# A change to a kernel

A Trainium2 kernel in raw Bass. Each change is traced through the code before it is run; then its result is given, and at the end why.

## The inputs

From the reference program:

~~~python
D_MODEL = 1024
BATCH = 1
SEQ = 2048
DEPTH = 1
CHUNK = 64
N_META = 16
HEAD_DIM = 64
A_HEADS = 8
A_KV_HEADS = 2
A_WINDOW = 128
A_WINDOW_CHUNKS = A_WINDOW // CHUNK
B_HEADS = 8
B_KV_RANK = 128
IDX_HEADS = 8
IDX_DIM = 64
TOPK_MAX = 256
B_Q_BLOCK = 64
D_FF = -(-8 * D_MODEL // (3 * 256)) * 256
DEEPNORM_ALPHA = (2 * DEPTH) ** 0.25
DEEPNORM_BETA = (8 * DEPTH) ** -0.25
A_Q = A_HEADS * HEAD_DIM
A_KV = A_KV_HEADS * HEAD_DIM
B_Q = B_HEADS * HEAD_DIM
IN_COLS = (A_Q, A_KV, A_KV, B_Q, B_KV_RANK, IDX_HEADS * IDX_DIM, IDX_DIM, IDX_HEADS, 2 * D_MODEL)
IN_WIDTH = sum(IN_COLS)
kernel_name = "hybrid_swa_sink_dsa_gated_deepnorm"
_drawn_inputs = setup_inputs
def setup_inputs(seed: int = 0) -> dict:
    key = jax.random.key(seed)
    ks = jax.random.split(key, 24)
    def nrm(k, shape, scale):
        return jax.random.normal(k, shape, jnp.float32) * scale
    beta = DEEPNORM_BETA
    return {
        "x": nrm(ks[0], (BATCH, SEQ, D_MODEL), 1.0),
        "meta_tokens": nrm(ks[1], (N_META, D_MODEL), 1.0),
        "ln0_g": 1.0 + nrm(ks[2], (D_MODEL,), 0.02),
        "ln0_b": nrm(ks[3], (D_MODEL,), 0.02),
        "w_in": nrm(ks[4], (DEPTH, D_MODEL, IN_WIDTH), D_MODEL ** -0.5),
        "b_gate": nrm(ks[5], (DEPTH, 2 * D_MODEL), 0.02),
        "kv_norm_g": 1.0 + nrm(ks[6], (DEPTH, B_KV_RANK), 0.02),
        "w_uk": nrm(ks[7], (DEPTH, B_HEADS, B_KV_RANK, HEAD_DIM), B_KV_RANK ** -0.5),
        "w_uv": nrm(ks[8], (DEPTH, B_HEADS, B_KV_RANK, HEAD_DIM), B_KV_RANK ** -0.5),
        "k_idx_g": 1.0 + nrm(ks[9], (DEPTH, IDX_DIM), 0.02),
        "k_idx_b": nrm(ks[10], (DEPTH, IDX_DIM), 0.02),
        "sinks": nrm(ks[11], (DEPTH, A_HEADS), 0.5),
        "w_o_a": nrm(ks[12], (DEPTH, A_Q, D_MODEL), A_Q ** -0.5 * beta),
        "w_o_b": nrm(ks[13], (DEPTH, B_Q, D_MODEL), B_Q ** -0.5 * beta),
        "w_out": nrm(ks[14], (DEPTH, D_MODEL, D_MODEL), D_MODEL ** -0.5 * beta),
        "ln1_g": 1.0 + nrm(ks[15], (DEPTH, D_MODEL), 0.02),
        "ln1_b": nrm(ks[16], (DEPTH, D_MODEL), 0.02),
        "w_ff_gate": nrm(ks[17], (DEPTH, D_MODEL, D_FF), D_MODEL ** -0.5),
        "w_ff_up": nrm(ks[18], (DEPTH, D_MODEL, D_FF), D_MODEL ** -0.5),
        "w_ff_down": nrm(ks[19], (DEPTH, D_FF, D_MODEL), D_FF ** -0.5 * beta),
        "ln2_g": 1.0 + nrm(ks[20], (DEPTH, D_MODEL), 0.02),
        "ln2_b": nrm(ks[21], (DEPTH, D_MODEL), 0.02),
    }
def setup_inputs(seed=0):
    import zlib
    import numpy as np
    out = dict(_drawn_inputs(seed))
    spreads = {}
    factors = {'meta_tokens': 8.0,
     'b_gate': 8.0,
     'kv_norm_g': 8.0,
     'k_idx_g': 5.134,
     'k_idx_b': 6.364,
     'sinks': 8.0,
     'ln1_g': 2.748,
     'ln1_b': 2.729,
     'ln2_g': 2.953,
     'ln2_b': 2.749}
    for name, (base, spread) in spreads.items():
        noise = np.random.default_rng([zlib.crc32(name.encode()), seed]).standard_normal(out[name].shape)
        drawn = base * np.exp(spread * noise) if base else spread * noise
        out[name] = __import__('jax').numpy.asarray(drawn.astype(out[name].dtype))
    for name, factor in factors.items():
        out[name] = (out[name] * factor).astype(out[name].dtype)
    return out
~~~

## The kernel

This version passes the check below. Parts that the changes do not touch are left out, as marked.

~~~python
from contextlib import ExitStack
import concourse.bass as bass
from concourse import mybir
ALU = mybir.AluOpType
ACT = mybir.ActivationFunctionType
AX = mybir.AxisListType.X
F32 = mybir.dt.float32
F32R = mybir.dt.float32r
I32 = mybir.dt.int32
BF16 = mybir.dt.bfloat16
P = 128
D = 1024
KT = D // P
SEQ = 2048
# ... lines 15 to 17 left out
HEADS = 8
# ... lines 19 to 22 left out
GROUP = 512
NG = SEQ // GROUP
TPG = GROUP // P
ALPHA = 2.0 ** 0.25
PAD = CHUNK
LP = L + PAD
BIG = 1e37
MARK = -3e38
R_QA, R_KA, R_VA, R_QB, R_CB, R_QI, R_KI, R_WI, R_GATE = 0, 512, 640, 768, 1280, 1408, 1920, 1984, 2048
SPLIT_CHUNKS = 16
GATE_COL = 1992
# ... lines 34 to 43 left out
PT = 4
# ... lines 45 to 52 left out
CELL, NPASS, RING, LEAD = 4 * GROUP, 2, 4, 3
def f32(ap):
    return ap.bitcast(F32)
class Scope(ExitStack):
    def __init__(self, nc, tag):
        super().__init__()
# ... lines 59 to 64 stand in the diff
        self.all_sems.append(self.enter_context(self.nc.semaphore(f"{self.tag}_{name}")))
        return self.all_sems[-1]
    def sems(self, name, n=2):
        return [self.sem(f"{name}{i}") for i in range(n)]
# ... lines 69 to 83 left out
def unit_order():
    many, left = len(OTHERS), len(LEFT)
    units = [(c, NG - 1, k) for k, c in enumerate(LEFT)]
    units += [(c, g, left + k) for k, c in enumerate(OTHERS[:many - 2]) for g in (2, 3)]
    units += [(OTHERS[k], g, left + k) for g in (2, 3) for k in (many - 2, many - 1)]
    half = len(units)
    return units + [(c, g, left + many + k) for k, c in enumerate(OTHERS) for g in (0, 1)], LEFT + 2 * OTHERS, half
# ... lines 91 to 117 left out
LAST_OF_LOAD = {k: max(u for u, x in enumerate(UNITS) if x[2] == k) for k in range(len(LOADS))}
# ... lines 119 to 126 left out
def project_and_select(nc, x, meta_tokens, ln0_g, ln0_b, w_in, b_gate, kv_norm_g, k_idx_g, k_idx_b, h0, proj, v_nat, h_kept, c_kept, dist_kept, late_score, w_uk, wuk_t):
    c_nat_kept, c_hi_kept, c_lo_kept = c_kept
    with Scope(nc, "pj") as s:
        h_hi, h_lo = [s.sb(f"h_hi{u}", [P, KT, GROUP], F32R) for u in range(2)], [s.sb(f"h_lo{u}", [P, KT, GROUP], F32R) for u in range(2)]
        ident = s.sb("ident", [P, P])
        raw = [s.sb(f"raw{u}", [P, KT, P]) for u in range(2)]
        first_hi, first_lo = s.sb("first_hi", [P, KT, P], F32R), s.sb("first_lo", [P, KT, P], F32R)
        id_ready = s.sem("id_ready")
        first_loaded = s.sems("first_loaded")
        of_units = (s.sems("w_loaded"), s.sem("hi_ready"), s.sem("lo_ready"), s.sem("acc_ready"), s.sem("acc_copied"), s.sems("stored", 3), s.sems("h_loaded"),
                    s.sem("g_loaded"), s.sem("key_loaded"), s.sem("nat_ready"), s.sem("square_ready"), s.sem("var_ready"), s.sem("rstd_ready"),
                    s.sem("norm_ready"), s.sem("back_ready"), s.sem("key_hi"), s.sem("key_lo"), s.sem("v_stored"), s.sems("n_stored"), s.sems("c_stored"))
        of_search = (s.sem("iota_ready"), s.sem("scale_ready"), s.sem("wi_loaded"), s.sem("wi_ready"), s.sem("widx_ready"), s.sem("qi_loaded"), s.sem("qi_hi"), s.sem("qi_lo"),
                     s.sem("idx_ready"), s.sem("rel_ready"), s.sem("rel_free"), s.sem("idx_done"), s.sems("count_ready"), s.sems("sign_ready"),
                     s.sems("cand_ready"), s.sems("kth_ready"), s.sem("fix_ready"), s.sem("fix_counted"), s.sem("dist_ready"), s.sem("dist_stored"))
        def columns(chunk):
            first = chunk * P if chunk < SPLIT_CHUNKS else chunk * P - (R_GATE - GATE_COL)
            return w_in[0].rearrange("(k p) c -> p k c", p=P)[:, :, first:first + P]
        with Scope(nc, "ln") as a:
# ... lines 146 to 157 left out
            half_ln = a.sb("half", [P, 1])
# ... lines 159 to 164 left out
            x_loaded, w_loaded = a.sems("x_loaded"), a.sems("w_loaded", len(FIRST_CHUNKS))
            var_ready, rstd_ready, centered, scaled, h_ready = a.sem("var_ready"), a.sem("rstd_ready"), a.sem("centered"), a.sem("scaled"), a.sem("h_ready")
            h_stored = a.sems("h_stored", 3)
            turned_ready, hi_ready, lo_ready = a.sem("turned_ready"), a.sem("hi_ready"), a.sem("lo_ready")
            held_hi_ready, held_lo_ready = a.sem("held_hi_ready"), a.sems("held_lo_ready")
            acc_ready, acc_copied = a.sem("acc_ready"), a.sem("acc_copied")
            part_stored, kept_stored = a.sems("part_stored", 3), a.sems("kept_stored")
# ... lines 172 to 191 left out
            with nc.Block() as block:
                @block.sync
                def _(sp):
# ... lines 195 to 246 left out
                def _(pool):
# ... lines 248 to 273 left out
                def _(dve):
# ... lines 275 to 310 left out
                def _(pe):
# ... lines 312 to 329 left out
                    def sums(k):
                        of = operands(k)
# ... lines 332 to 334 left out
                    def sums_with_meta(k):
                        of, of_meta = operands(k), operands(k + 1)
# ... lines 337 to 350 left out
                def _(act):
# ... lines 352 to 394 left out
            done_with = a.all_sems
        with Scope(nc, "se") as a:
            w_hi, w_lo = [first_hi, a.sb("w_hi", [P, KT, P], F32R)], [first_lo, a.sb("w_lo", [P, KT, P], F32R)]
# ... lines 398 to 414 left out
            score = late_score
# ... lines 416 to 427 left out
            half = a.sb("half", [P, 2])
# ... lines 429 to 435 left out
            KEY_TILES = [(j, min(P, L - j)) for j in range(0, L, P)]
# ... lines 437 to 469 left out
            with nc.Block() as block:
                @block.sync
                def _(sp):
# ... lines 473 to 478 left out
                    def load_keys(j):
                        first, n = KEY_TILES[j]
# ... lines 481 to 509 left out
                    def store_keys(j):
                        first, n = KEY_TILES[j]
# ... lines 512 to 514 left out
                    def store_natural(j):
                        first, n = KEY_TILES[j]
# ... lines 517 to 569 left out
                def _(pool):
# ... lines 571 to 575 left out
                    def low_part(k, quarters=range(4)):
                        for e in quarters:
                            if e == 0:
                                pool.wait_ge(hi_ready, k + 1)
                            of = slice(2 * e, 2 * e + 2)
# ... lines 581 to 717 left out
                def _(pe):
# ... lines 719 to 796 left out
                def _(act):
# ... lines 798 to 823 left out
                    def high_keys(j):
                        first, n = KEY_TILES[j]
# ... lines 826 to 909 left out
                def _(dve):
                    def normalize(j):
                        n, of = KEY_TILES[j][1], nat_of(j)
# ... lines 913 to 934 left out
                    def low_keys(j):
                        first, n = KEY_TILES[j]
# ... lines 937 to 1092 left out
                    def part_a(n, half):
# ... lines 1094 to 1096 left out
                        elif q:
# ... lines 1098 to 1109 left out
                    for n in range(FIRST_STEP, LAST_STEP + 1):
# ... lines 1111 to 1132 left out
                        if n == -15:
                            dve.wait_ge(widx_ready, 2)
                            first_pair()
# ... lines 1136 to 1142 stand in the diff
        c_nat = s.sb("c_nat", [P, 17 * P])
        wuv = s.sb("wuv", [P, HEADS, DH])
# ... lines 1145 to 1151 stand in the diff
        c_hi = s.sb("c_hi", [P, L], F32R)
        slope, neg_slope, inv_slope = s.sb("slope", [P, HEADS]), s.sb("neg_slope", [P, HEADS]), s.sb("inv_slope", [P, HEADS])
# ... lines 1154 to 1180 left out
        id_ready, const_ready, w_loaded, c_loaded = s.sem("id_ready"), s.sem("const_ready"), s.sem("w_loaded"), s.sems("c_loaded")
        iota_ready, iota_used = s.sem("iota_ready"), s.sem("iota_used")
        qa_loaded, qb_loaded, v_loaded, dist_loaded = s.sem("qa_loaded"), s.sem("qb_loaded"), s.sem("v_loaded"), s.sems("dist_loaded")
        q_scaled = s.sem("q_scaled")
        count_ready, sign_ready, cand_ready, kth_ready = s.sems("count_ready"), s.sems("sign_ready"), s.sems("cand_ready"), s.sems("kth_ready")
        fix_ready, fix_counted = s.sem("fix_ready"), s.sem("fix_counted")
        log_ready, log_free, u_ready, p_ready = s.sem("log_ready"), s.sem("log_free"), s.sem("u_ready"), s.sem("p_ready")
        turn_ready, turn_free, pt_free = s.sems("turn_ready"), s.sems("turn_free"), s.sems("pt_free", PT)
# ... lines 1189 to 1191 left out
        stats_a, exp_a, raw_ready, o_ready, out_ready, attn_stored = s.sem("stats_a"), s.sem("exp_a"), s.sem("raw_ready"), s.sem("o_ready"), s.sem("out_ready"), s.sem("attn_stored")
# ... lines 1193 to 1195 left out
        def transposed_in(n):
# ... lines 1197 to 1199 left out
            first, second = latents[:cut], latents[cut:]
            if h in (2, 4) and t:
                first = first + [("out", t - 1, h // 2 - 1)]
            if h >= 4:
                second = second + [("window", t, h - 4)]
            return first, second
# ... lines 1206 to 1247 left out
        with nc.Block() as block:
            @block.sync
            def _(sp):
                cols = slice(PAD + META, PAD + META + P)
                sp.dma_start(qb[:, :, :], proj[R_QB:R_QB + 512, cols].rearrange("(j p) c -> p j c", p=P)).then_inc(qb_loaded, 16)
                sp.dma_start(wuv[:, :, :], w_uv[0].rearrange("h r d -> r h d")).then_inc(w_loaded, 16)
                sp.dma_start(sink_u[:, :], sinks.to_broadcast([P, HEADS])).then_inc(w_loaded, 16)
                for half in range(2):
                    sp.dma_start(k_win[half * DH:half * DH + DH, :, 0:META],
                                 proj[R_KA:R_KA + P, PAD:PAD + META].rearrange("(k d) c -> d k c", d=DH)).then_inc(w_loaded, 16)
                sp.dma_start(v_win[0:META, 0, :], v_nat[PAD:PAD + META, :]).then_inc(w_loaded, 16)
                first = width(1)
                for a, b in ((0, first), (first, L)):
# ... lines 1261 to 1265 left out
                def load_distances(t):
                    if t >= 2:
                        sp.wait_ge(log_free, log_at["log", HEADS * (t - 1) - 1, len(blocks(t - 2)) - 1] + 1)
                    sp.dma_start(dist[t % 2][:, 0:width(t)], dist_kept[t, :, 0:width(t)]).then_inc(dist_loaded[t % 2], 16)
                def load_qb(t):
                    sp.wait_ge(misc_ready, misc_at["absorbed", t - 1, 1] + 1)
                    cols = slice(t * P + PAD + META, t * P + PAD + META + P)
                    sp.dma_start(qb[:, :, :], proj[R_QB:R_QB + 512, cols].rearrange("(j p) c -> p j c", p=P)).then_inc(qb_loaded, 16)
                def load_window(t):
                    if t:
                        sp.wait_ge(stats_a, t)
                    cols = slice(t * P + PAD + META, t * P + PAD + META + P)
                    w0 = t * P + META
                    sp.dma_start(qa[:, :, :], proj[R_QA:R_QA + 512, cols].rearrange("(j p) c -> p j c", p=P)).then_inc(qa_loaded, 16)
                    for half in range(2):
                        sp.dma_start(k_win[half * DH:half * DH + DH, :, META:WA],
                                     proj[R_KA:R_KA + P, w0:w0 + WIN].rearrange("(k d) c -> d k c", d=DH)).then_inc(qa_loaded, 16)
                def load_values(t):
# ... lines 1284 to 1286 left out
                    sp.dma_start(v_win[META:WH, 0, :], v_nat[w0:w0 + WH - META, :]).then_inc(v_loaded, 16)
                    sp.dma_start(v_win[:, 1, :], v_nat[w0 + WH - META:w0 + WH - META + WH, :]).then_inc(v_loaded, 16)
                def store(branch, t):
                    sp.wait_ge(out_ready, 2 * t + branch + 1)
                    sp.dma_start(attn[branch * 512:branch * 512 + 512, t * P:t * P + P].rearrange("(j p) c -> p j c", p=P),
                                 o_t[branch][:, :, :]).then_inc(attn_stored, 16)
# ... lines 1293 to 1296 left out
                for t in range(TILES - 1):
                    if t == 1:
                        for sem in done_with:
# ... lines 1300 to 1303 left out
                    load_window(t + 1)
                    if t:
# ... lines 1306 to 1311 stand in the diff
                store(1, TILES - 1)
                sp.wait_ge(attn_stored, 32 * TILES)
            @block.gpsimd
            def _(pool):
# ... lines 1316 to 1456 left out
            def _(pe):
# ... lines 1458 to 1507 left out
                def weigh(item):
                    u, k = turn_at[item]
                    v, _ = pt_at[item]
# ... lines 1511 to 1598 left out
            def _(act):
# ... lines 1600 to 1707 left out
            def _(dve):
# ... lines 1709 to 1863 left out
                for n in range(STEPS):
# ... lines 1865 to 1878 left out
                        window_statistics(t)
                    if h in (3, 4) and t + 1 < TILES:
# ... lines 1881 to 1887 stand in the diff
        resid_all = s.sb("resid", [P, 2 * TPG, D])
        sum1 = s.sb("sum1", [P, 2, GROUP])
        snap = s.sb("snap", [P, 4, GROUP])
# ... lines 1891 to 1907 stand in the diff
        def both(pair):
            return pair[:, :, :, :].rearrange("p e k c -> p (e k) c")
# ... lines 1910 to 1912 left out
        w_hi, w_lo = [[w_all[:, e, u * D:u * D + D] for u in range(2)] for e in range(2)]
        gates = [gates_all[:, 2 * u:2 * u + 2, :] for u in range(2)]
        fstage = resid_all[:, 2:4, :].rearrange("p a (b c) -> p (a b) c", c=GROUP)
# ... lines 1916 to 1932 stand in the diff
        mix_ready, mix_hi_ready, mix_lo_ready = s.sem("mix_ready"), s.sem("mix_hi_ready"), s.sem("mix_lo_ready")
        pair_free = s.sems("pair_free", TPG)
# ... lines 1935 to 1937 left out
        job_loaded, job_done, job_stored = s.sems("job_loaded"), s.sem("job_done"), s.sems("job_stored")
        h_loaded, h_hi_ready, h_lo_ready = s.sems("h_loaded"), s.sem("h_hi_ready"), s.sem("h_lo_ready")
        raw_loaded, sum_ready, f_hi_ready, f_lo_ready = s.sems("raw_loaded", 3), s.sems("sum_ready"), s.sem("f_hi_ready"), s.sem("f_lo_ready")
        product_ready, snapped, corner_ready, silu_ready, feat_ready = (s.sem("product_ready"), s.sem("snapped"), s.sem("corner_ready"),
                                                                        s.sem("silu_ready"), s.sem("feat_ready"))
        feat_stored = s.sems("feat_stored", 3)
        fsum_ready, fsum_stored = s.sem("fsum_ready"), s.sems("fsum_stored", 4)
        fq_loaded, b_loaded, resid_loaded = s.sems("fq_loaded", 5), s.sems("b_loaded", RING), s.sems("resid_loaded")
# ... lines 1946 to 1948 left out
        h2_ready, out_stored = s.sem("h2_ready"), outer.all_sems
        def use1(g, b):
# ... lines 1951 to 1959 stand in the diff
            a = n - 1
            return a if g and 0 <= a < TPG else None
        order = []
        for g in range(NG):
            for n in range(KT):
                order.append((n % 2, ("mix", g, n)))
                if turned_behind(g, n) is not None:
                    order.append((2 + turned_behind(g, n) % 2, ("turn", g - 1, turned_behind(g, n))))
# ... lines 1968 to 1970 left out
        for a in range(TPG):
            for i, item in enumerate(x for p, x in order if p == a):
                pair_at[item] = (a, i)
        FREED = [sum(p == a for p, _ in order) for a in range(TPG)]
        LAST_TURNS = {5 + 2 * a: a for a in range(TPG)}
        NQ, NI = len(PRODUCTS), FT // 2
        after = NI * (NQ - 1)
        NORMS = {after + k: (0, 0, a) for a, k in enumerate((1, 4, 8, 12))} | {after + k: (0, 1, a) for a, k in enumerate((16, 20, 24, 28))}
        NORMS |= {after + NI * NQ + k: (1, 0, a) for a, k in enumerate((1, 4, 6, 8))}
        HALF_STATS = {after + NI * NQ + k: a for a, k in enumerate((2, 5, 7, 9))}
        PER_IT = 2 * NQ
        F_STEPS, D_STEPS = NPASS * NI * PER_IT, NPASS * NQ * NI
        Z, X, W = 0, 2, 4
# ... lines 1984 to 1995 left out
        def f_operand(it, q, m):
            b = raw_f[(2 * it + m) % 3]
# ... lines 1998 to 2001 left out
        def h_source(p, q, e):
            ks = slice(2 * e, 2 * e + 2)
            late = slice(4 + 2 * e, 6 + 2 * e)
            return {"A11": h1_turned_d[2 * p][:, ks, :], "A12": h1_turned_d[2 * p][:, late, :], "S2": comb[p, 3][:, ks, :], "S1": comb[p, 0][:, ks, :],
                    "S3": comb[p, 2][:, ks, :], "A22": comb[p, 1][:, ks, :], "S4": h1_turned_d[2 * p + 1][:, late, :]}[PRODUCTS[q]]
        def b_source(q, k):
            even, odd = w_down[2 * k * P:2 * k * P + P, :], w_down[2 * k * P + P:2 * k * P + 2 * P, :]
            return {"A11": even[:, 0:GROUP], "A12": odd[:, 0:GROUP], "S2": down_comb[3][:, k, :], "S1": down_comb[0][:, k, :], "S3": down_comb[2][:, k, :],
                    "S4": odd[:, GROUP:D], "A22": down_comb[1][:, k, :]}[DOWN[q]]
# ... lines 2011 to 2014 left out
        def of_step(d):
            return d // NI // NQ, d // NI % NQ, d % NI
# ... lines 2017 to 2026 stand in the diff
                        sp.wait_ge(gates_used[u], 4 * g + n // 2)
                    if g == NG - 1:
                        sp.wait_ge(job_stored[1], 16)
                    for b in range(2):
                        row = n * P + R_GATE + b * D
                        sp.dma_start(gates[u][:, b, :], proj[row:row + P, g * GROUP + PAD + META:(g + 1) * GROUP + PAD + META]).then_inc(gates_loaded[u], 16)
                def load_w_out(g, c):
                    u = c % 2
                    if c >= 2:
                        sp.wait_ge(lo_ready[u], use1(g, KT + c))
                    elif g:
                        sp.wait_ge(lo_ready[u], use1(g - 1, 2 * KT - 2 + c) + 1)
                    sp.dma_start(raw[u], w_out[c * P:c * P + P, :]).then_inc(w_loaded[u], 16)
# ... lines 2040 to 2043 left out
                def load_job(i):
                    kind, p, k = JOBS[i]
                    dst = job_m[i % 2] if i < TPG else job_f
# ... lines 2047 to 2058 left out
                    for u in range(2):
                        if kind == "h":
                            src = h1_turned_d[2 * p + u].rearrange("p (b k) c -> p b k c", b=2)[:, :, k, :]
                        else:
                            src = w_down[2 * k * P:2 * k * P + 2 * P, u * GROUP:u * GROUP + GROUP].rearrange("(b p) c -> p b c", p=P)
                        sp.dma_start(dst[:, 2 * u:2 * u + 2, :], src).then_inc(job_loaded[i % 2], 16)
                def store_job(i):
                    kind, p, k = JOBS[i]
                    src = job_m[i % 2] if i < TPG else job_f
                    to = comb[p] if kind == "h" else down_comb
                    sp.wait_ge(job_done, i + 1)
                    sp.dma_start(to[:, :, k, :].rearrange("t p c -> p t c"), src).then_inc(job_stored[i % 2], 16)
# ... lines 2071 to 2081 left out
                    sp.dma_start(hstage[e], h_source(p, q, e)).then_inc(h_loaded[e], 16)
                def load_raw(j):
                    it, m = divmod(j, 2)
# ... lines 2085 to 2092 stand in the diff
                    c = it % NI * 2 * P
                    sp.dma_start(raw_f[j % 3], (w_up if m else w_gate).rearrange("(k p) c -> p k c", p=P)[:, :, c:c + 2 * P]).then_inc(raw_loaded[j % 3], 16)
                def store_feature(it, at, c):
# ... lines 2096 to 2111 left out
                def load_b(d):
                    p, q, k = of_step(d)
                    if d >= RING:
                        sp.wait_ge(b_lo_ready, d - RING + 1)
# ... lines 2116 to 2119 left out
                    sp.dma_start(b_raw[:, d % RING, :], b_source(q, k)).then_inc(b_loaded[d % RING], 16)
                def load_resid_tile(a):
                    sp.wait_ge(out_stored[a], 16)
# ... lines 2123 to 2136 stand in the diff
                            load_gates(g, n - 1)
                            load_gates(g, n)
                        if n in (2, 4):
# ... lines 2140 to 2160 left out
                for step in range(F_STEPS):
# ... lines 2162 to 2188 left out
                    if it == NPASS * NI - 1:
# ... lines 2190 to 2195 left out
                        if r == 8:
                            for d in range(RING):
                                load_b(d)
                sp.wait_ge(product_ready, F_STEPS)
                for d in range(D_STEPS):
                    p, q, k = of_step(d)
                    n = NQ * p + q
                    if d + RING < D_STEPS:
                        load_b(d + RING)
# ... lines 2205 to 2222 left out
            def _(pool):
                pool.memset(half[:, :], -0.5)
                make_identity(nc, pool, ident, const_ready)
                pool.drain()
                def low_part(g, b):
# ... lines 2228 to 2236 stand in the diff
                    pool.wait_ge(mix_hi_ready, KT * g + n + 1)
                    pool.tensor_tensor(mix_lo[:, n, :], mixed[n % 2], f32(mix_hi[:, n, :]), ALU.subtract).then_inc(mix_lo_ready, 1)
# ... lines 2239 to 2254 left out
                def low_weight(step):
                    it, q, m = split_step(step)
                    pool.wait_ge(f_hi_ready, step + 1)
                    pool.tensor_tensor(ring[:, step % RING, 1, :].rearrange("p (k c) -> p k c", c=P), f_operand(it, q, m),
                                       f32(ring[:, step % RING, 0, :]).rearrange("p (k c) -> p k c", c=P), ALU.subtract).then_inc(f_lo_ready, 1)
                def low_b(d):
                    pool.wait_ge(b_hi_ready, d + 1)
                    pool.tensor_tensor(ring[:, d % RING, 1, :], b_raw[:, d % RING, :], f32(ring[:, d % RING, 0, :]), ALU.subtract).then_inc(b_lo_ready, 1)
# ... lines 2263 to 2267 left out
                for g in range(NG):
# ... lines 2269 to 2273 left out
                    for c in range(KT):
                        if c + 2 < KT:
                            low_part(g, KT + c + 2)
                        elif g + 1 < NG:
# ... lines 2278 to 2310 left out
            def _(act):
                def high_block(g, b):
                    if b >= 2 * KT:
                        g, b = g + 1, b - 2 * KT
                    if g == NG:
# ... lines 2316 to 2335 stand in the diff
                def high_mix(g, n):
                    act.wait_ge(mix_ready, KT * g + n + 1)
                    act.activation(mix_hi[:, n, :], mixed[n % 2], ACT.Copy).then_inc(mix_hi_ready, 1)
                def turned_h1(g, a):
                    last = g == NG - 1
                    dst = last_turned_to if last else turned_to[a % 2]
# ... lines 2342 to 2346 left out
                    for b in range(2):
                        act.wait_ge(h1_turned, 2 * TPG * g + 2 * a + b + 1)
                        end = act.activation(dst[b].rearrange("p (k c) -> p k c", c=P), bank[:, 2 * pair + b, :].rearrange("p (k c) -> p k c", c=P), ACT.Copy)
                    end.then_inc(pair_free[pair], 1)
                    act.drain()
                    for b in range(2):
                        act.dma_start(h1_turned_d[g][:, 4 * b:4 * b + 4, a * P:a * P + P], dst[b].rearrange("p (k c) -> p k c", c=P)).then_inc(h1_stored, 16)
# ... lines 2354 to 2360 stand in the diff
                        act.wait_ge(nat_stored, 16 * (g - 1))
                    act.dma_start(resid[g % 2], h0[g * GROUP + META:(g + 1) * GROUP + META, :].rearrange("(a p) d -> p a d", p=P)).then_inc(h0_loaded, 16)
# ... lines 2363 to 2365 left out
                def high_h(piece):
# ... lines 2367 to 2370 left out
                    elif q < 3:
                        act.wait_ge(att_lo_ready, KT * NG)
                        act.wait_ge(w_used[1], use1(NG - 1, KT - 1) + 1)
                    elif q < 6:
                        act.wait_ge(w_used[1], use1(NG - 1, 2 * KT - 1) + 1)
# ... lines 2376 to 2378 left out
                    act.activation(hop[q][0][:, 2 * e:2 * e + 2, :], hstage[e], ACT.Copy).then_inc(h_hi_ready, 1)
                def high_weight(step):
# ... lines 2381 to 2386 left out
                    if step >= RING:
                        act.wait_ge(product_ready, step - RING + 1)
                    else:
                        for u in range(2):
                            act.wait_ge(lo_ready[u], use1(NG - 1, KT - 2 + u) + 1)
                    act.activation(ring[:, step % RING, 0, :].rearrange("p (k c) -> p k c", c=P), f_operand(it, q, m), ACT.Copy).then_inc(f_hi_ready, 1)
                def snapshot(step):
# ... lines 2394 to 2397 left out
                    elif q == 4:
                        act.wait_ge(feat_ready, 1)
                    act.activation(snap[:, 2 * m + (q == 2), :], bank[:, Z + m, :], ACT.Copy).then_inc(snapped, 1)
                def silu(it, nth, c):
                    if c == 0:
                        if it == 1:
                            act.wait_ge(nat_stored, 16 * NG)
                        elif it:
                            act.wait_ge(feat_stored[c], 16 * (it - 1))
                            act.wait_ge(fsum_ready, 4 * (it - 1))
                    elif it:
# ... lines 2409 to 2411 left out
                    elif c == 3:
                        act.wait_ge(h1_stored, 32 * TPG * NG)
                    if nth == 2:
                        act.wait_ge(product_ready, f_step(it, 5, 0) + 1)
                        src = bank[:, Z, :]
                    else:
                        act.wait_ge(corner_ready, 6 * it + {0: 1, 1: 3, 3: 5}[nth])
                        src = snap[:, int(nth == 3), :]
                    act.activation(quadrant(it, c), src, ACT.Silu).then_inc(silu_ready, 1)
                def high_a(d):
# ... lines 2422 to 2426 left out
                    else:
                        act.wait_ge(d_used, d - RING + 1)
                    act.activation(a_ring[:, d % RING, 0, :], d_operand(n, k), ACT.Copy).then_inc(a_hi_ready, 1)
                def high_b(d):
                    act.wait_ge(b_loaded[d % RING], 16 * (d // RING + 1))
                    if d < RING:
                        act.wait_ge(product_ready, F_STEPS - RING + d + 1)
                    else:
                        act.wait_ge(d_used, d - RING + 1)
                    act.activation(ring[:, d % RING, 0, :], b_raw[:, d % RING, :], ACT.Copy).then_inc(b_hi_ready, 1)
# ... lines 2437 to 2445 left out
                def scale(p, h, a):
                    act.wait_ge(centered2, norm_index(p, h, a) + 1)
                    act.wait_ge(rstd_ready, TPG * (NG + 2 * p + h) + a + 1)
                    act.activation(resid[h][:, a, :], resid[h][:, a, :], ACT.Copy, scale=rstd[:, a:a + 1]).then_inc(scaled2, 1)
# ... lines 2450 to 2543 left out
            def _(dve):
# ... lines 2545 to 2586 left out
                def center(p, h, a):
                    stage, tile, last = NG + 2 * p + h, resid[h], (p, h) == (NPASS - 1, 1)
                    of = half_stats if last else stats
# ... lines 2590 to 2658 left out
                def gather(p, q, a):
# ... lines 2660 to 2664 left out
                    h, b, first = {0: (0, 0, True), 1: (0, 0, False), 2: (0, 1, True), 3: (1, 1, True), 4: (1, 1, False), 5: (0, 1, False), 6: (1, 0, True)}[q]
# ... lines 2666 to 2668 left out
                    src = bank[:, (0 if q in (0, 2, 4, 6) else TPG) + a, :]
# ... lines 2670 to 2784 left out
            def _(pe):
# ... lines 2786 to 2788 left out
                def turned(dst, u, first, count, hi, lo, hi_first, waits=None):
                    for c in range(count):
                        if waits is not None:
                            pe.wait_ge(att_lo_ready, waits + c + 1)
# ... lines 2793 to 2836 left out
                def product(step):
# ... lines 2838 to 2851 left out
                    elif q == 3:
# ... lines 2853 to 2857 left out
                    dst = bank[:, {0: Z, 1: X, 2: Z, 3: W, 4: Z, 5: Z, 6: W}[q] + m, :]
                    hi, lo = [ring[:, step % RING, e, :].rearrange("p (k c) -> p k c", c=P) for e in range(2)]
                    for k in range(4):
                        last = matmul3(pe, dst, hi[:, k, :], lo[:, k, :], hop[q][0][:, k, :], hop[q][1][:, k, :], k == 0 and q in (0, 1, 3), k == 3, q not in (0, 1, 3))
                    last.then_inc(product_ready, 1)
                def down(d):
# ... lines 2864 to 2874 left out
                    hi, lo = [a_ring[:, d % RING, e, :] for e in range(2)]
                    for a in range(TPG):
                        if k == 0 and before >= 0:
                            pe.wait_ge(added, TPG * before + a + 1)
                        at = slice(a * P, a * P + P)
                        last = matmul3(pe, bank[:, (0 if q in (0, 2, 4, 6) else TPG) + a, :], hi[:, at], lo[:, at], ring[:, d % RING, 0, :], ring[:, d % RING, 1, :],
# ... lines 2881 to 2897 left out
def build(nc, x, meta_tokens, ln0_g, ln0_b, w_in, b_gate, kv_norm_g, w_uk, w_uv, k_idx_g, k_idx_b, sinks, w_o_a, w_o_b,
          w_out, ln1_g, ln1_b, w_ff_gate, w_ff_up, w_ff_down, ln2_g, ln2_b, out, phases=4):
    h0 = nc.dram_tensor("h0", (L, D), F32, kind="Internal").ap()
    proj = nc.dram_tensor("proj", (4096, LP), F32, kind="Internal").ap()
    v_nat = nc.dram_tensor("v_nat", (LP, P), F32, kind="Internal").ap()
    attn = nc.dram_tensor("attn", (D, SEQ), F32, kind="Internal").ap()
    h_kept = nc.dram_tensor("h_kept", (2, 2, P, KT * GROUP), F32, kind="Internal").ap()
# ... lines 2905 to 2919 stand in the diff
            comb = nc.dram_tensor("comb", (NPASS, 4, P, 4, GROUP), F32, kind="Internal").ap()
# ... lines 2921 to 2927 stand in the diff
    import numpy as np
    import concourse.bacc as bacc
# ... lines 2930 to 2932 left out
    for name in _INS:
        a = np.ascontiguousarray(inputs[name])
        arrays[f"in_{name}"] = a
        args.append(nc.dram_tensor(f"in_{name}", a.shape, mybir.dt.from_np(a.dtype), kind="ExternalInput").ap())
    args.append(nc.dram_tensor("out_0", (1, SEQ, D), F32, kind="ExternalOutput").ap())
# ... lines 2938 to 2940 left out
~~~

## The check

Each version is built for the chip and then run in the instruction-level simulator with its race detector on. The run must end, and the outputs must be finite and agree with the reference within bounds. A version can fail by a data race, a semaphore race, a deadlock, NaN or inf, wrong values, a read of memory that it has not written, or a refusal by the build. The simulator fills memory that was never written with NaN and refuses most reads of bytes that still belong to an earlier tile. The race detector takes semaphore waits and drains, with what follows from them, as order. Queue order serves between TensorE's matmuls and transposes, except in the row-tile case below; on another engine it does not order a compute instruction's write after an earlier compute instruction's read, whatever the distance. It also counts as data races, when nothing orders them, two engines on one PSUM bank and 32-partition quadrant, reads included; two matmuls from different row tiles of one tiling mode into one bank and quadrant; and two Pool instructions in which different Q7 cores both read or both write the same 16 partitions, the cores being counted from each operand's start partition. A wait on an engine's compute instruction covers its earlier compute instructions. Most reads of SBUF or PSUM bytes last written under another tensor's name are refused, padding included.

## Change 1, to the kernel above

~~~diff
--- before.py
+++ after.py
@@ -59,6 +59,8 @@
         self.nc, self.tag, self.all_sems = nc, tag, []
     def sb(self, name, shape, dt=F32):
         return self.enter_context(self.nc.sbuf_tensor(f"{self.tag}_{name}", shape, dt))
+    def far(self, name, shape, dt=F32):
+        return self.enter_context(self.nc.sbuf_tensor(f"{self.tag}_{name}", shape, dt, side="right"))
     def ps(self, name, shape):
         return self.enter_context(self.nc.psum_tensor(f"{self.tag}_{name}", shape, F32))
     def sem(self, name):
@@ -1136,7 +1138,7 @@
                         if measured(n) is not None and n < 0:
                             distances(measured(n))
     return s.all_sems
-def attention(nc, proj, v_nat, wuk_t, w_uv, sinks, attn, c_kept, dist_kept, score, done_with):
+def attention(nc, proj, v_nat, wuk_t, w_uv, sinks, attn, c_kept, dist_kept, score, done_with, early, early_loaded, w_o_a, w_o_b):
     c_nat_kept, c_hi_kept, c_lo_kept = c_kept
     with Scope(nc, "at") as s:
         ident = s.sb("ident", [P, P])
@@ -1145,7 +1147,7 @@
         qa, qb = s.sb("qa", [P, HEADS // 2, P]), s.sb("qb", [P, HEADS // 2, P])
         v_win = s.sb("v_win", [WH, 2, P])
         ql_hi, ql_lo = [s.sb(f"ql_hi{u}", [P, HEADS, P], F32R) for u in range(2)], [s.sb(f"ql_lo{u}", [P, HEADS, P], F32R) for u in range(2)]
-        p_t = [s.sb(f"p_t{u}", [P, 4, P]) for u in range(PT)]
+        p_t = [early[1][:, KT // 2 + u, :].rearrange("p (m c) -> p m c", m=4) for u in range(PT)]
         ctx_t = s.sb("ctx_t", [P, HEADS, P])
         o_nat = [s.sb(f"o_nat{b}", [P, HEADS * DH]) for b in range(2)]
         o_t = [s.sb(f"o_t{b}", [P, 4, P]) for b in range(2)]
@@ -1306,6 +1308,12 @@
                         store(0, t - 1)
                         store(1, t - 1)
                     load_values(t + 1)
+                    if t == 5:
+                        for e, src in enumerate((w_o_a, w_o_b)):
+                            sp.dma_start(early[0][:, 4 * e:4 * e + 4, :], src.rearrange("(k p) c -> p k c", p=P)[:, :, 0:GROUP]).then_inc(early_loaded[0], 16)
+                    if t == 6:
+                        sp.wait_ge(attn_stored, 32 * TPG)
+                        sp.dma_start(early[1][:, 0:4, :], attn[0:512, 0:GROUP].rearrange("(k p) c -> p k c", p=P)).then_inc(early_loaded[1], 16)
                 store(0, TILES - 2)
                 store(1, TILES - 2)
                 store(0, TILES - 1)
@@ -1881,7 +1889,7 @@
                         low_absorbed(t + 1, h - 3)
                     search(n)
 def mix_and_ffn(nc, proj, attn, h0, h1_turned_d, h1_nat, comb, f_kept, down_comb, w_o_a, w_o_b, w_out, ln1_g, ln1_b, w_gate, w_up, w_down,
-                ln2_g, ln2_b, out, outer):
+                ln2_g, ln2_b, out, outer, first, early, early_loaded):
     with Scope(nc, "ff") as s:
         ident = s.sb("ident", [P, P])
         ln = [s.sb(f"ln{n}", [P, D]) for n in range(2)]
@@ -1891,17 +1899,16 @@
         spare = s.sb("spare", [P, GROUP])
         bank = s.ps("bank", [P, 8, GROUP])
         with Scope(nc, "ff_rounded") as r:
-            ring = r.sb("ring", [P, RING, 2, GROUP], F32R)
             pairs = [r.sb(f"pair{q}", [P, 2, 4, GROUP], F32R) for q in range(len(PRODUCTS))]
-            a_ring = r.sb("a_ring", [P, RING, 2, GROUP], F32R)
-        w_o_first = s.sb("w_o", [P, KT // 2, D])
         with Scope(nc, "ff_mixing") as r:
-            att = r.sb("att", [P, KT, GROUP])
+            w_o_second = r.sb("w_o_second", [P, KT, GROUP])
             beneath = r.sb("beneath", [P, 10 * CELL])
             gates_all, turned_all = r.sb("gates", [P, 4, GROUP]), r.sb("turned", [P, 4, GROUP])
+        first.close()
+        ring, a_ring = [s.far(name, [P, RING, 2, GROUP], F32R) for name in ("ring", "a_ring")]
         f_q = [s.sb(f"f_q{u}", [P, FT // 2, GROUP]) for u in range(5)]
         rest = s.sb("rest", [P, 2 * len(PRODUCTS) * CELL - 5 * FT // 2 * GROUP])
-        raw_all = s.sb("raw", [P, 3 * KT * 2 * P])
+        raw_last = s.sb("raw", [P, KT * 2 * P])
         stats, mean_var = s.sb("stats", [P, TPG, 2, 6]), s.sb("mv", [P, TPG, 2])
         half_stats = s.sb("half_stats", [P, TPG, 2, 6])
         var_eps, rstd, half = s.sb("ve", [P, TPG]), s.sb("rstd", [P, TPG]), s.sb("half", [P, 1])
@@ -1916,17 +1923,18 @@
         fsums = resid_all[:, 4:7, :].rearrange("p a (b c) -> p (a b) c", c=GROUP)
         turned_to = [[turned_all[:, 2 * u + b, :] for b in range(2)] for u in range(2)]
         last_turned_to = [spare[:, :], fstage[:, 3, :]]
-        raw = [raw_all[:, 4 * D + u * D:4 * D + u * D + D] for u in range(2)]
-        w_o_half = [w_o_first[:, :, :], raw_all[:, 0:4 * D].rearrange("p (k c) -> p k c", c=D)]
+        raw = [raw_last[:, u * D:u * D + D] for u in range(2)]
+        w_o_part, att = [early[0][:, :, :], w_o_second[:, :, :]], early[1]
         part_a, part_b, mixed = snap[:, 0, :], snap[:, 1, :], [snap[:, 2 + u, :] for u in range(2)]
         hop = [[pairs[q][:, e, :, :] for e in range(2)] for q in range(len(PRODUCTS))]
         hstage = [resid_all[:, e, :].rearrange("p (k c) -> p k c", c=GROUP) for e in range(2)]
         job_f = resid_all[:, 0:2, :].rearrange("p a (b c) -> p (a b) c", c=GROUP)
         job_m = [turned_all[:, :, :], gates_all[:, :, :]]
-        raw_f = [raw_all[:, u * 2 * D:u * 2 * D + 2 * D].rearrange("p (k c) -> p k c", c=2 * P) for u in range(3)]
-        b_raw = raw_all[:, 4 * D:6 * D].rearrange("p (s c) -> p s c", c=GROUP)
+        raw_f = [att[:, 4 * u:4 * u + 4, :].rearrange("p k c -> p (k c)").rearrange("p (k c) -> p k c", c=2 * P) for u in range(2)]
+        raw_f.append(raw_last[:, :].rearrange("p (k c) -> p k c", c=2 * P))
+        b_raw = raw_last[:, :].rearrange("p (s c) -> p s c", c=GROUP)
         const_ready, ln_loaded = s.sem("const_ready"), s.sem("ln_loaded")
-        w_o_loaded = s.sems("w_o_loaded", KT // 2)
+        w_o_loaded = s.sems("w_o_loaded")
         w_loaded, hi_ready, lo_ready, w_used = s.sems("w_loaded"), s.sems("hi_ready"), s.sems("lo_ready"), s.sems("w_used")
         att_loaded, att_hi_ready, att_lo_ready, h0_loaded = s.sems("att_loaded"), s.sem("att_hi_ready"), s.sem("att_lo_ready"), s.sem("h0_loaded")
         gates_loaded, gates_used = s.sems("gates_loaded"), s.sems("gates_used")
@@ -1951,9 +1959,8 @@
             return KT * g + b // 2
         def loaded1(g, c):
             return 16 * (KT // 2 * g + c // 2 + 1)
-        def block_parts(b):
-            dst = slice(0, KT // 2), slice(KT // 2, KT)
-            return [(d, h[:, :, b * P:b * P + P]) for d, h in zip(dst, w_o_half)]
+        def block_part(b):
+            return w_o_part[b // 4][:, :, b % 4 * P:b % 4 * P + P]
         def as_k(t):
             return t.rearrange("p (k c) -> p k c", c=P)
         def turned_behind(g, n):
@@ -2017,10 +2024,10 @@
         with nc.Block() as block:
             @block.sync
             def _(sp):
-                def load_w_o(quarter):
-                    c = slice(2 * quarter * P, 2 * quarter * P + 2 * P)
-                    for dst, src in zip(w_o_half, (w_o_a, w_o_b)):
-                        sp.dma_start(dst[:, :, c], src.rearrange("(k p) c -> p k c", p=P)[:, :, c]).then_inc(w_o_loaded[quarter], 16)
+                def load_w_o(v):
+                    c, of = slice(2 * v * P, 2 * v * P + 2 * P), slice(GROUP + 2 * v * P, GROUP + 2 * v * P + 2 * P)
+                    for e, src in enumerate((w_o_a, w_o_b)):
+                        sp.dma_start(w_o_second[:, 4 * e:4 * e + 4, c], src.rearrange("(k p) c -> p k c", p=P)[:, :, of]).then_inc(w_o_loaded[v], 16)
                 def load_gates(g, n):
                     u = n % 2
                     if 4 * g + n // 2:
@@ -2085,8 +2092,7 @@
                     if j >= 3:
                         sp.wait_ge(f_lo_ready, f_step((j - 3) // 2, NQ - 1, (j - 3) % 2) + 1)
                     elif j < 2:
-                        for u in range(2):
-                            sp.wait_ge(lo_ready[u], use1(NG - 1, KT - 2 + u) + 1)
+                        sp.wait_ge(att_lo_ready, KT * NG)
                     else:
                         for u in range(2):
                             sp.wait_ge(lo_ready[u], KT * NG)
@@ -2123,14 +2129,12 @@
                     sp.dma_start(resid[0][:, a, :], h1_nat[2][:, a * D:a * D + D]).then_inc(resid_loaded[0], 16)
                 def load_resid(p, h):
                     sp.dma_start(resid[h].rearrange("p a d -> p (a d)"), h1_nat[2 * p + h]).then_inc(resid_loaded[h], 16)
-                load_w_o(0)
                 load_gates(0, 0)
                 load_gates(0, 1)
+                load_w_o(0)
                 load_w_o(1)
                 for n, v in enumerate((ln1_g, ln1_b)):
                     sp.dma_start(ln[n][:, :], v.to_broadcast([P, D])).then_inc(ln_loaded, 16)
-                load_w_o(2)
-                load_w_o(3)
                 for g in range(NG):
                     for n in range(2 if g == 0 else 0, KT):
                         if n % 2:
@@ -2228,9 +2232,7 @@
                     u = b % 2
                     pool.wait_ge(hi_ready[u], use1(g, b) + 1)
                     if b < KT:
-                        for d, src in block_parts(b):
-                            last = pool.tensor_tensor(as_k(w_lo[u])[:, d, :], src, as_k(f32(w_hi[u]))[:, d, :], ALU.subtract)
-                        last.then_inc(lo_ready[u], 1)
+                        pool.tensor_tensor(as_k(w_lo[u]), block_part(b), as_k(f32(w_hi[u])), ALU.subtract).then_inc(lo_ready[u], 1)
                     else:
                         pool.tensor_tensor(w_lo[u], raw[u], f32(w_hi[u]), ALU.subtract).then_inc(lo_ready[u], 1)
                 def low_mix(g, n):
@@ -2316,20 +2318,23 @@
                         return
                     u = b % 2
                     if b < KT:
-                        if g == 0:
-                            act.wait_ge(w_o_loaded[b // 2], 32)
+                        if g == 0 and b < 4:
+                            act.wait_ge(early_loaded[0], 32)
+                        elif g == 0:
+                            act.wait_ge(w_o_loaded[b // 2 - 2], 32)
                         if use1(g, b):
                             act.wait_ge(w_used[u], use1(g, b))
-                        for d, src in block_parts(b):
-                            last = act.activation(as_k(w_hi[u])[:, d, :], src, ACT.Copy)
-                        last.then_inc(hi_ready[u], 1)
+                        act.activation(as_k(w_hi[u]), block_part(b), ACT.Copy).then_inc(hi_ready[u], 1)
                     else:
                         act.wait_ge(w_loaded[u], loaded1(g, b - KT))
                         if use1(g, b):
                             act.wait_ge(w_used[u], use1(g, b))
                         act.activation(w_hi[u], raw[u], ACT.Copy).then_inc(hi_ready[u], 1)
                 def high_att(g, k):
-                    act.wait_ge(att_loaded[k // 4], 16 * (g + 1))
+                    if k < 4 and g == 0:
+                        act.wait_ge(early_loaded[1], 16)
+                    else:
+                        act.wait_ge(att_loaded[k // 4], 16 * (g + k // 4))
                     if g:
                         act.wait_ge(w_used[1], use1(g - 1, KT - 1) + 1)
                     act.activation(att_hi[:, k, :], att[:, k, :], ACT.Copy).then_inc(att_hi_ready, 1)
@@ -2354,7 +2359,7 @@
                 def load_att(g):
                     if g:
                         act.wait_ge(att_lo_ready, KT * g)
-                    for e in range(2):
+                    for e in range(0 if g else 1, 2):
                         act.dma_start(att[:, 4 * e:4 * e + 4, :], attn[e * 512:e * 512 + 512, g * GROUP:(g + 1) * GROUP].rearrange("(k p) c -> p k c", p=P)).then_inc(att_loaded[e], 16)
                 def load_h0(g):
                     if g >= 2:
@@ -2905,15 +2910,17 @@
     c_kept = (nc.dram_tensor("c_nat_kept", (L, P), F32, kind="Internal").ap(), nc.dram_tensor("c_hi_kept", (P, L), F32, kind="Internal").ap(),
               nc.dram_tensor("c_lo_kept", (P, L), F32, kind="Internal").ap())
     dist_kept = nc.dram_tensor("dist_kept", (TILES, P, L), F32, kind="Internal").ap()
-    with Scope(nc, "out") as outer:
+    with Scope(nc, "out") as outer, Scope(nc, "early") as kept, Scope(nc, "early") as first:
         outer.sems("stored", TPG + 1)
+        early_loaded = kept.sems("loaded")
         with Scope(nc, "late") as s:
             late_score = [s.sb("score0", [P, 2, L - 2 * P]), s.sb("score1", [P, 2, L])]
             wuk_t = s.sb("wuk_t", [P, HEADS // 2, P])
             done_with = project_and_select(nc, x, meta_tokens, ln0_g, ln0_b, w_in, b_gate, kv_norm_g, k_idx_g, k_idx_b, h0, proj, v_nat, h_kept, c_kept, dist_kept,
                                           late_score, w_uk, wuk_t)
+            early = [first.far(f"half{u}", [P, KT, GROUP]) for u in range(2)]
             if phases > 2:
-                attention(nc, proj, v_nat, wuk_t, w_uv, sinks, attn, c_kept, dist_kept, late_score, done_with)
+                attention(nc, proj, v_nat, wuk_t, w_uv, sinks, attn, c_kept, dist_kept, late_score, done_with, early, early_loaded, w_o_a[0], w_o_b[0])
         if phases > 3:
             h1_turned = nc.dram_tensor("h1_turned", (NG, P, KT, GROUP), F32, kind="Internal").ap()
             h1_nat = nc.dram_tensor("h1_nat", (NG, P, TPG * D), F32, kind="Internal").ap()
@@ -2921,7 +2928,7 @@
             f_kept = nc.dram_tensor("f_kept", (NPASS, len(PRODUCTS), P, FT // 2, GROUP), F32, kind="Internal").ap()
             down_comb = nc.dram_tensor("down_comb", (4, P, FT // 2, GROUP), F32, kind="Internal").ap()
             mix_and_ffn(nc, proj, attn, h0, h1_turned, h1_nat, comb, f_kept, down_comb, w_o_a[0], w_o_b[0], w_out[0], ln1_g, ln1_b,
-                        w_ff_gate[0], w_ff_up[0], w_ff_down[0], ln2_g, ln2_b, out, outer)
+                        w_ff_gate[0], w_ff_up[0], w_ff_down[0], ln2_g, ln2_b, out, outer, first, early, early_loaded)
 _INS = ["x", "meta_tokens", "ln0_g", "ln0_b", "w_in", "b_gate", "kv_norm_g", "w_uk", "w_uv", "k_idx_g", "k_idx_b", "sinks",
         "w_o_a", "w_o_b", "w_out", "ln1_g", "ln1_b", "w_ff_gate", "w_ff_up", "w_ff_down", "ln2_g", "ln2_b"]
 def kernel(**inputs):
~~~

### Trace

1. Hunks in order.
 - `far`: allocates with `side="right"`.
 - `attention`: takes `early`, `early_loaded` and the w_o weights.
 - `p_t`: becomes four views of `early[1]`.
 - SP loop: new loads at `t == 5` and `t == 6`.
 - `mix_and_ffn`: `ring` and `a_ring` move to the right after `first.close()`; `w_o_second` replaces `att` in ff_mixing; `raw_all` becomes `raw_last`.
 - Views: `w_o_part`, `att`, `raw_f`, `b_raw`; `w_o_loaded` goes from 4 semaphores to 2.
 - `block_part`, `load_w_o`, and the `load_raw` wait for j < 2.
 - SP prologue order; Pool `low_part`; Act `high_block`, `high_att`, `load_att`.
 - `build`: scopes `kept` and `first`, `early` as two [128, 8, 512] tensors.

2. Names. Both new scopes carry the tag "early", but one makes `early_loaded0/1` semaphores and the other `early_half0/1` tensors, so no name repeats. `kept` outlives both phases, so `early_loaded` survives from attention to mixing. `first.close()` runs inside `mix_and_ffn`; the later exit of an emptied ExitStack does nothing.

3. Space in mixing. Before: ring 16 KiB, pairs 7 x 16 = 112, and raw_all 24 over a_ring, 152 KiB in all. After: pairs 112 (w_o_second 16 + beneath 80 + gates 8 + turned 8 = 112; f_q 5 x 22 + rest 2 = 112), raw_last 8, and ring plus a_ring 32 on the right: 152 KiB. No growth. In attention, `early` adds 32 KiB and the old `p_t` gave back 8, so it grows by 24 KiB. The total there needs omitted allocations (1154 to 1180) and cannot be formed.

4. What lies under what. `half0` is allocated first on the right, then `half1`; after the close, `ring` (4 x 2 x 512 x 4 = 16 KiB) and then `a_ring` take the right side in the same order and sizes. On a stack allocator ring lies over half0 (first w_o half) and a_ring over half1 (`att`, and `raw_f[0..1]`). Earlier, ring lay over `w_o_first` and a_ring over `raw_f[0..1]`, so a_ring keeps its old relation to the raw buffers.

5. `p_t`. `early[1][:, 4 + u, :]` is [128, 512], split m=4 into [128, 4, 128], the old shape, float32. PT is 4, so rows 4 to 7 serve. The t == 6 load writes rows 0:4 only, so it is disjoint. Writer and reader both use the name `early_half1`.

6. Load at t == 5: does anything use half0 then? Only the two w_o DMAs write it: rows 0:4 from w_o_a, 4:8 from w_o_b, columns 0:512. Each adds 16, so `early_loaded[0]` ends at 32, and `high_block` waits for 32. It needs no wait on attention's compute.

7. Load at t == 6 reads `attn[0:512, 0:GROUP]`, columns of tiles 0 to 3. The wait is `attn_stored` at 128, eight stores. By then the loop has issued stores for tiles 0 to 5, twelve of them, up to 192. Could tiles 4 and 5 meet the count while a tile 3 store is in flight? The Trainium skill's DMA page says completions are not FIFO per issuing engine, so the bare count does not prove it. However, `o_t` has one buffer per branch: `o_t[b]` for tile 4 may be overwritten only after store (b, 3) has read it out and signalled. SP issues `store(b, 4)` only after `out_ready` reaches 2*4+b+1. Hence both tile 3 stores have signalled before SP reaches this wait, and the value is already at least 128 on every schedule. The line by which the o_t writer waits is omitted; without it the base would itself overwrite a buffer being stored. Later stores touch columns 512 and up.

8. Can SP hang there? The 128 comes from stores already issued, so the wait needs nothing behind it on SP.

9. Mixing, first group. `high_att(0, k)`: k < 4 waits `early_loaded[1]` at 16; k >= 4 waits `att_loaded[1]` at 16*(0+1). `load_att(0)` issues only e = 1, giving 16. At g = 1: `att_loaded[0]` has 16 and the wait is 16*(1+0); `att_loaded[1]` has 32 and the wait is 32. At g = 3: 48 and 64 match. The e = 1 load overwrites the old p_t rows. That follows the attention block, whose last SP wait, `attn_stored` at 32*TILES, comes after every output that used p_t.

10. w_o blocks. b = 0..3 read `early[0]` columns b*128; b = 4..7 read `w_o_second` columns (b-4)*128, filled from source columns 512 + 256v. b = 4, 5 wait index 0; b = 6, 7 wait index 1; each receives two DMAs, 32. `as_k(w_hi[u])` is [128, 8, 128], equal to `block_part`, with k order w_o_a then w_o_b as before. Each block still adds one to `hi_ready` and `lo_ready`, so `use1` counts stand. Pool reads SBUF only, so the operands are legal. Its read follows `hi_ready`, which follows the load wait.

11. Overwriting w_o_second by pair 0. Pair 0 formerly covered `att`. The printed branch for q < 3 waits `att_lo_ready` at 32 and `w_used[1]` at `use1(3, 7) + 1` = 28. PE's use of block 7 needs Pool's low part of block 7, and a wait on Pool covers its blocks 4 to 6. Those in turn follow Act's high parts. So all reads of w_o_second are over. The `if` above this branch is omitted; the text fits a later-pass case.

12. Overwriting half0 by `ring`. For step < RING, `high_weight` waits `lo_ready[u]` at use1(3, 6+u)+1 = 28, which includes blocks 0 to 3 of the last group. Act's own reads precede through `hi_ready`. Closed by that wait rather than queue order.

13. Overwriting `att` by raw_f. `load_raw(0)` and `load_raw(1)` wait `att_lo_ready` at KT*NG = 32, the last VectorE read of att, which follows Act's via `att_hi_ready`. The removed lo_ready wait guarded w_o bytes no longer under these buffers. Sizes: att[:, 4u:4u+4, :] is 2048 floats, KT*256. `raw_f[2]` is `raw_last`, shared with `raw` and `b_raw` exactly as raw_all[4D:6D] was, and j = 2 still waits both lo_ready at 32.

14. SP prologue. `load_gates(0, 0)` and `(0, 1)` have no wait at g = 0, so moving `load_w_o` behind them blocks nothing.

15. Weighing. No certain fault stands. The riskiest new access is the attn read at t == 6; the line that closes it is `sp.wait_ge(out_ready, 2 * t + branch + 1)` in front of the tile 4 stores, together with the single `o_t` buffer. The remaining exposure is attention's 24 KiB and the right-side placement, neither of which printed lines refute. The forecast is that the version will pass.

Verdict before the run: it passes the check (chance of passing: 77 in 100).

### Result

The version passed the check. It also gave the right result on a Trainium2 chip.

## Why change 1 passed

A near version read memory that it had not written, or went out of bounds:

~~~text
RuntimeError: Attempt to read data for sbuf tensor ff_mixing_w_o (id: 193) accessed memory that's potentially conflicting with
  - at_early0 (line 63, 
~~~

From that version to this one (the hunks that bear on the fault; 4 others are left out):

~~~diff
--- before.py
+++ after.py
@@ -1147,8 +1147,6 @@
         qa, qb = s.sb("qa", [P, HEADS // 2, P]), s.sb("qb", [P, HEADS // 2, P])
         v_win = s.sb("v_win", [WH, 2, P])
-        early = [s.far(f"early{u}", [P, KT, GROUP], F32R) for u in range(2)]
-        ql_hi = [early[1][:, 4 + 2 * u:6 + 2 * u, :].rearrange("p k c -> p (k c)").rearrange("p (h q) -> p h q", h=HEADS) for u in range(2)]
-        ql_lo = [s.sb(f"ql_lo{u}", [P, HEADS, P], F32R) for u in range(2)]
-        p_t = [s.sb(f"p_t{u}", [P, 4, P]) for u in range(PT)]
+        ql_hi, ql_lo = [s.sb(f"ql_hi{u}", [P, HEADS, P], F32R) for u in range(2)], [s.sb(f"ql_lo{u}", [P, HEADS, P], F32R) for u in range(2)]
+        p_t = [early[1][:, KT // 2 + u, :].rearrange("p (m c) -> p m c", m=4) for u in range(PT)]
         ctx_t = s.sb("ctx_t", [P, HEADS, P])
         o_nat = [s.sb(f"o_nat{b}", [P, HEADS * DH]) for b in range(2)]
@@ -1904,8 +1902,8 @@
             pairs = [r.sb(f"pair{q}", [P, 2, 4, GROUP], F32R) for q in range(len(PRODUCTS))]
         with Scope(nc, "ff_mixing") as r:
-            w_o_first, att = r.far("w_o", [P, KT, GROUP]), r.far("att", [P, KT, GROUP])
             w_o_second = r.sb("w_o_second", [P, KT, GROUP])
             beneath = r.sb("beneath", [P, 10 * CELL])
             gates_all, turned_all = r.sb("gates", [P, 4, GROUP]), r.sb("turned", [P, 4, GROUP])
+        first.close()
         ring, a_ring = [s.far(name, [P, RING, 2, GROUP], F32R) for name in ("ring", "a_ring")]
         f_q = [s.sb(f"f_q{u}", [P, FT // 2, GROUP]) for u in range(5)]
@@ -1927,5 +1925,5 @@
         last_turned_to = [spare[:, :], fstage[:, 3, :]]
         raw = [raw_last[:, u * D:u * D + D] for u in range(2)]
-        w_o_part = [w_o_first[:, :, :], w_o_second[:, :, :]]
+        w_o_part, att = [early[0][:, :, :], w_o_second[:, :, :]], early[1]
         part_a, part_b, mixed = snap[:, 0, :], snap[:, 1, :], [snap[:, 2 + u, :] for u in range(2)]
         hop = [[pairs[q][:, e, :, :] for e in range(2)] for q in range(len(PRODUCTS))]
@@ -2913,7 +2911,7 @@
               nc.dram_tensor("c_lo_kept", (P, L), F32, kind="Internal").ap())
     dist_kept = nc.dram_tensor("dist_kept", (TILES, P, L), F32, kind="Internal").ap()
-    with Scope(nc, "out") as outer, Scope(nc, "early") as first:
+    with Scope(nc, "out") as outer, Scope(nc, "early") as kept, Scope(nc, "early") as first:
         outer.sems("stored", TPG + 1)
-        early_loaded = first.sems("loaded")
+        early_loaded = kept.sems("loaded")
         with Scope(nc, "late") as s:
             late_score = [s.sb("score0", [P, 2, L - 2 * P]), s.sb("score1", [P, 2, L])]
@@ -2921,6 +2919,7 @@
             done_with = project_and_select(nc, x, meta_tokens, ln0_g, ln0_b, w_in, b_gate, kv_norm_g, k_idx_g, k_idx_b, h0, proj, v_nat, h_kept, c_kept, dist_kept,
                                           late_score, w_uk, wuk_t)
+            early = [first.far(f"half{u}", [P, KT, GROUP]) for u in range(2)]
             if phases > 2:
-                attention(nc, proj, v_nat, wuk_t, w_uv, sinks, attn, c_kept, dist_kept, late_score, done_with, early_loaded, w_o_a[0], w_o_b[0])
+                attention(nc, proj, v_nat, wuk_t, w_uv, sinks, attn, c_kept, dist_kept, late_score, done_with, early, early_loaded, w_o_a[0], w_o_b[0])
         if phases > 3:
             h1_turned = nc.dram_tensor("h1_turned", (NG, P, KT, GROUP), F32, kind="Internal").ap()
~~~

The easiest place to break was the handover from attention to mixing. SP loads w_o columns 0 to 511 and the first half of `att` during attention, and `high_block` and `high_att` read them in the next phase.

The check refuses most reads of bytes last written under another tensor's name; that rule comes from the check and the message. In the near version attention wrote `s.far(f"early{u}", ...)` while mixing read the same bytes through a fresh `r.far("w_o", [P, KT, GROUP])`. The message names exactly that pair: a read of `ff_mixing_w_o` conflicting with `at_early0`. `r.far("att", ...)` would likely have been refused next (not run).

Here `early = [first.far(f"half{u}", [P, KT, GROUP]) for u in range(2)]` allocates once, outside both phases. Attention receives it, and mixing takes `early[0][:, :, :]` and `att = early[1]`, so writer and reader share a name. `first.close()` then gives the space to `ring` and `a_ring`, which are written before they are read. `kept` holds `early_loaded` past that close.

Order across the handover is kept by `act.wait_ge(early_loaded[0], 32)` and `act.wait_ge(early_loaded[1], 16)`.

The trace in hindsight. The waits in steps 9 to 13 (16, 48 and 64, 28, 32) and the sums of 152 and 24 KiB agree with the code.

Step 2 came nearest the deciding fact: `early_half0/1` is one pair of tensors and `kept` outlives the close. The name check is made only for `p_t`, in step 5; for the w_o and `att` halves across phases, where the near version failed, it is never spelled out. Step 15 ranked the attn read highest instead.

Step 7 rested on an omitted wait by the writer of `o_t`, step 11 on an omitted `if` and PE lines, and step 4 on a guess about right-side placement. The pass settles that attention's 24 KiB fit and that no race was reported for this run.

To carry over. When a load is moved into an earlier phase than its reader, check that both phases use the same tensor object rather than a second allocation expected at the same address, and that its semaphores' scope outlives the last wait. Where its own scope is closed before the last read, as `first.close()` does here, check that whatever is allocated over its bytes waits for that read, as in step 12.
